# A change to a kernel

A Trainium2 kernel in raw Bass. Each change is traced through the code before it is run; then its result is given, and at the end why.

## The inputs

From the reference program:

~~~python
D_MODEL = 1024
BATCH = 1
SEQ = 512
DEPTH = 1
HY_WIDTH = 512
HY_GROUPS = 8
HY_ORDER = 2
HY_EMB = 33
HY_BANDS = (HY_EMB - 1) // 2
HY_FILT_HIDDEN = 64
HY_FAST_DECAY = 0.3
HY_SLOW_DECAY = 1.5
HY_DECAY_TARGET = 1e-2
HY_MAX_DECAY = math.log(HY_DECAY_TARGET) / HY_FAST_DECAY
HY_MIN_DECAY = math.log(HY_DECAY_TARGET) / HY_SLOW_DECAY
HY_COLS = 3 * HY_WIDTH
RW_WIDTH = 512
RW_HEAD = 64
RW_HEADS = RW_WIDTH // RW_HEAD
RW_LORA_W = 64
RW_LORA_A = 64
RW_LORA_G = 128
RW_GN_EPS = 64e-5
RW_SIZES = [RW_WIDTH, RW_WIDTH, RW_WIDTH, RW_LORA_W, RW_LORA_W, RW_LORA_A, RW_LORA_A, RW_LORA_G]
RW_OFFSETS = [sum(RW_SIZES[:i + 1]) for i in range(len(RW_SIZES) - 1)]
RW_COLS = sum(RW_SIZES)
GATE_COLS = 2 * D_MODEL
IN_COLS = HY_COLS + RW_COLS + GATE_COLS
FFN_HIDDEN = ((8 * D_MODEL + 3 * 256 - 1) // (3 * 256)) * 256
DN_ALPHA = (2.0 * DEPTH) ** 0.25
DN_BETA = (8.0 * DEPTH) ** -0.25
LN_EPS = 1e-5
DEPTH_2 = 2
N_MIXERS = 2
MLA_HEADS = 8
MLA_Q_LORA = 256
MLA_V = 128
def setup_inputs(seed=0):
    out = dict(first_inputs(seed))
    for name, value in second_inputs(seed + 1).items():
        if name != "x":
            out[name + "_2"] = value
    return out
def setup_inputs(seed=0):
    import zlib
    import numpy as np
    out = dict(_drawn_inputs(seed))
    spreads = {}
    factors = {'hy_conv_b': 8.0,
     'hy_filt_b1': 5.184,
     'hy_filt_b2': 4.902,
     'hy_filt_b3': 3.768,
     'hy_sin_freq': 8.0,
     'rw_w2': 6.246,
     'rw_a0': 8.0,
     'rw_a2': 2.994,
     'rw_k_k': 8.0,
     'rw_k_a': 6.172,
     'rw_gn_w': 8.0,
     'rw_gn_b': 8.0,
     'ln1_b': 2.724,
     'ln2_b': 2.877,
     'mla_q_norm_2': 8.0,
     'mla_kv_norm_2': 8.0,
     'hgrn_lb_logits_2': 8.0,
     'hgrn_out_norm_2': 5.924}
    for name, (base, spread) in spreads.items():
        noise = np.random.default_rng([zlib.crc32(name.encode()), seed]).standard_normal(out[name].shape)
        drawn = base * np.exp(spread * noise) if base else spread * noise
        out[name] = __import__('jax').numpy.asarray(drawn.astype(out[name].dtype))
    for name, factor in factors.items():
        out[name] = (out[name] * factor).astype(out[name].dtype)
    return out
~~~

## The kernel

This version passes the check below. Parts that the changes do not touch are left out, as marked.

~~~python
import math
from contextlib import ExitStack
import numpy as np
import concourse.bass as bass
from concourse import mybir
ALU = mybir.AluOpType
ACT = mybir.ActivationFunctionType
F32 = mybir.dt.float32
F32R = mybir.dt.float32r
I32 = mybir.dt.int32
U32 = mybir.dt.uint32
P = 128
# ... lines 13 to 51 left out
def shape_constants():
# ... lines 53 to 62 left out
    ang = (w[:, None] * f[None, :]).astype(f32)
    c["feats"] = np.ascontiguousarray(np.concatenate([t, np.cos(ang), -np.sin(ang)], axis=-1).T.astype(f32))
# ... lines 65 to 72 left out
    row, to = i[:, None] % RC, i[None, :RC]
# ... lines 74 to 103 left out
def build(nc, t, c, out):
    with ExitStack() as ctx:
# ... lines 106 to 117 left out
        def wait(eng, s, value):
            if not (isinstance(value, int) and value <= 0):
                eng.wait_ge(s, value)
# ... lines 121 to 188 left out
        def load_chunk(sp, base, i, j, src, view=None):
# ... lines 190 to 192 left out
            dst = ring[:, slot, :] if view is None else view(ring[:, slot, :])
            sp.dma_start(dst, src).then_inc(weights_in[slot], 16)
# ... lines 195 to 252 left out
        def stage_setup():
# ... lines 254 to 269 left out
            def sp(e):
# ... lines 271 to 279 left out
                for dst, name in ((ones, "ones"), (half_ones, "half_ones")):
                    e.dma_start(dst[:, :], c[name]).then_inc(params_in, 16)
# ... lines 282 to 315 left out
        def stage_hyena(params):
# ... lines 317 to 349 left out
            def sp(e):
# ... lines 351 to 354 left out
                for h in range(2):
                    at = 64 * h
                    for dst, src in ((fw[at:at + 33, 0:64], t["hy_filt_w1"][0]), (fw[half_(h), 64:128], t["hy_filt_w2"][0]),
                                     (fw[half_(h), 128:192], t["hy_filt_w3"][0]), (feats[at:at + 33, :], c["feats"])):
                        e.dma_start(dst, src).then_inc(net_in, 16)
# ... lines 360 to 375 left out
            def act(e):
                s = nc.scalar
                e.wait_ge(*params["ready"])
                for n in range(12):
# ... lines 380 to 382 left out
                    if n in (2, 4, 6):
                        e.wait_ge(f_arg, n // 2)
                        s.activation(hid, arg, ACT.Sin).then_inc(f_sin, 1)
# ... lines 386 to 519 left out
            def dve(e):
# ... lines 521 to 523 left out
                for n in range(12):
# ... lines 525 to 530 left out
                    e.sem_inc(hy_tile_free, 1)
                    if n == 3:
                        e.sem_inc(rows_ready, 1)
                    if n in (1, 3, 5):
# ... lines 535 to 538 left out
                        reduce_angle(v, link, arg, rnd)
                        e.sem_inc(f_arg, 1)
# ... lines 541 to 546 left out
                    if n in (9, 11):
# ... lines 548 to 553 left out
                        e.sem_inc(rows_ready, 1)
                odd_half = lambda ft: PS[:, 4 * ft + 2:4 * ft + 4, :]
                for ft in range(2):
# ... lines 557 to 560 left out
                    e.sem_inc(spec_read, 1)
                parity = lambda z: z.rearrange("p (m two) -> p two m", two=2)
                for o in range(2):
                    def fold(ft):
# ... lines 565 to 568 left out
                        e.sem_inc(spec_read, 1)
                    def filtered(ft):
# ... lines 571 to 574 left out
                        e.sem_inc(y_spec, 1)
# ... lines 576 to 593 left out
            def pool(e):
# ... lines 595 to 602 left out
                e.sem_inc(pool_done, 1)
            parts.append(dict(sp=sp, act=act, pe=pe, dve=dve, pool=pool, chunks=base + 12, starts=True))
        dve_count, act_count, pool_count = [0], [0], [0]
        def reduce_angle(v, link, A, R):
            link(v.tensor_scalar(R, A, 1.0 / TWO_PI, ROUND, ALU.mult, ALU.add))
            link(v.tensor_scalar(R, R, ROUND, None, ALU.subtract))
            for part in (PI_HI, PI_MID, PI_LO):
                link(v.scalar_tensor_tensor(A, R, -part, A, ALU.mult, ALU.add))
            link(v.tensor_scalar(A, A, PI_CLAMP, -PI_CLAMP, ALU.min, ALU.max))
        def stage_rwkv():
# ... lines 613 to 702 left out
            def act(e):
                s = nc.scalar
                for dst, src in ((masks, c["rw_mask"].rearrange("m p c -> p m c")), (first, c["rw_first"].rearrange("m p c -> p m c")),
# ... lines 706 to 709 left out
                    e.dma_start(dst, src).then_inc(rw_in, 16)
                front = lambda ht, k: front_act(e, ht, k)
                post = lambda ht, k: post_act(e, ht, k)
                early = lambda k: tail["high"](e, k)
# ... lines 714 to 723 left out
                for ht in range(HT):
                    for n, (bank, dst) in enumerate(zip(TURNED, (Bt[:, 0], Kt[:, 0], At[:, 0], Bt[:, 1], Kt[:, 1], At[:, 1], Vt))):
                        e.wait_ge(turned, 7 * ht + n + 1)
                        wait(e, yb_done, ht)
                        if n in (2, 5):
                            for p, src in enumerate((PS[:, bank, 0:256], PS[:, 7, 256 * (n // 5):256 * (n // 5) + 256])):
                                ins = s.activation(dst[:, :, hf_(p)], src.rearrange("p (t c) -> p t c", t=TT), ACT.Copy)
                            ins.then_inc(by_token, 1)
                        else:
                            s.activation(dst, PS[:, bank, :].rearrange("p (t c) -> p t c", t=TT), ACT.Copy).then_inc(by_token, 1)
# ... lines 734 to 1049 left out
            def front_dve(e, link, ht, k):
# ... lines 1051 to 1081 left out
                elif k == 15:
                    e.wait_ge(bonus_done, ht + 1)
                    link(v.tensor_tensor(k_, HA, v_, ALU.mult))
                    e.sem_inc(front_read, 1)
                elif k >= 16:
# ... lines 1087 to 1094 left out
                    else:
# ... lines 1096 to 1098 left out
                        e.sem_inc(chan_ready, 1)
# ... lines 1100 to 1120 left out
            def dve(e):
# ... lines 1122 to 1125 left out
                early = lambda k: tail["low"](e, k)
# ... lines 1127 to 1131 left out
                for n, tile in enumerate(order):
# ... lines 1133 to 1136 left out
                    e.sem_inc(rw_used, 1)
# ... lines 1138 to 1230 left out
        def stage_mix(tail):
# ... lines 1232 to 1357 left out
            tail.update(high=y_high, low=y_low, x_high=x_high, x_low=x_low, turn=turn, act_end=act_end, pe_end=pe_end,
# ... lines 1359 to 1477 left out
        def stage_norm(wdram, aT, kt, alpha, gsrc, bsrc, x_waits=None, starts=None, seam=None):
# ... lines 1479 to 1485 left out
            gb_in, summed, var_ready, sd_ready, normed, turned, hi, x_low = (shared(f"norm_{n}") for n in (
                "gain_in", "summed", "variance", "deviation", "normed", "turned", "hi", "low"))
# ... lines 1488 to 1509 left out
            def act(e):
# ... lines 1511 to 1514 left out
                high(e, 0)
                deviation(e, 1)
                high(e, 1)
# ... lines 1518 to 1521 left out
                high(e, 2)
                deviation(e, 3)
                high(e, 3)
# ... lines 1525 to 1528 left out
            def high(e, tt):
# ... lines 1530 to 1555 left out
            def dve(e):
                v = nc.vector
                link = Chain(e, dve_link, dve_count[0])
                def low(tt):
# ... lines 1560 to 1565 left out
                for tt in range(TT):
# ... lines 1567 to 1577 left out
                    if tt == 2:
                        low(1)
# ... lines 1580 to 1583 left out
                    if tt == 1:
                        low(0)
                low(2)
                low(3)
# ... lines 1588 to 1590 left out
            ahead.update(act_end=lambda e: None, pe_end=lambda e: None, dve_end=lambda e, link: None,
                         order=(2, 3, 0, 1), low=(after, ahead_low), base=after)
# ... lines 1593 to 1608 left out
        def stage_ffn_hidden(wg, wu, ucol, ahead):
# ... lines 1610 to 1666 left out
                    if isinstance(i, int) and i == 0:
                        continue
                    if not isinstance(i, int):
                        e.wait_ge(hid, t0 + n - 1)
                    for q in range(2):
                        columns(PS[:, 2 * h + q, :], chunk_split(e, base, i, 2 * h + q), (xhi, xlo)).then_inc(chunks_done, 1)
            def dve(e):
                v = nc.vector
                for i, h in pairs(e):
                    n = 2 * i + h
                    e.wait_ge(sig_done, t0 + n + 1)
                    v.tensor_tensor(pr[:, h, :], sg[:, h, :], PS[:, bank(i, 2 * h), :], ALU.mult).then_inc(prod, 1)
                    e.wait_ge(chunks_done, base + TAIL if isinstance(i, int) and i == 0 else base + 2 * n + 2)
                    e.wait_ge(prod, t0 + n + 1)
                    v.tensor_tensor(hv[:, h, :], pr[:, h, :], PS[:, bank(i, 2 * h + 1), :], ALU.mult).then_inc(hid_f, 1)
                    e.wait_ge(hid_hi, t0 + n + 1)
                    v.tensor_tensor(tile_of(hT[1], n), hv[:, h, :], tile_of(hT[0], n).bitcast(F32),
                                    ALU.subtract).then_inc(hid, 1)
            parts.append(dict(sp=sp, act=act, pe=pe, dve=dve, head=ahead["low"]))
            def starts(e, k, tt):
                if k == 0:
                    if tt >= 2:
                        e.wait_ge(hid, t0 + FT - 3 + tt)
                    elif tt == 0:
                        e.wait_ge(hid, t0 + FT - 2)
            return hT, starts
        def stage_mla(ahead):
            PB = 4
            oT = Area("attention", at=0, end=XT).split("attention", MH, SEQ)
            a = Area("mla")
            cT, sT = a(SEQ), a(SEQ)
            def in_place(name, *shape):
                at = a.take(shape)
                return tuple(place(f"mla_{name}{n}", at, [P, *shape], dt)[(slice(None),) * (1 + len(shape))]
                             for n, dt in (("", F32), ("_low", F32R)))
            wuq, wuq_lo = in_place("up_queries", 2, MH * (NOPE + ROPE))
            ukv_at = STAGE + a.at
            wukv, wukv_lo = in_place("up_keys_values", 2, MH * (NOPE + MV))
            cq, cq_lo = in_place("latents", 4, SEQ)
            inv_freq, swap, R, causal, eps = a(1), a(P), a(SEQ), a(P), a(1)
            def over(name, at, *shape, dt=F32):
                return place(f"mla_{name}", at, [P, *shape], dt)[(slice(None),) * (1 + len(shape))]
            pm_at, pt_at, low_at = a.take((PB, SEQ)), a.take((2, SEQ)), a.take((MH, SEQ))
            Pm, cq_hi = over("probs", pm_at, PB, SEQ), over("latents_high", pm_at, 4, SEQ, dt=F32R)
            posi = Pm[:, 0, :].bitcast(I32)
            PT, sq = over("probs_by_key", pt_at, 2, SEQ), over("latent_squares", pt_at, 2, SEQ)
            turn, turn_lo = over("turned", pt_at, 2, SEQ), over("turned_low", pt_at, 2, SEQ, dt=F32R)
            kn_lo = over("keys_low", low_at, MH, SEQ, dt=F32R)
            posf, rs_ = (over(n, low_at + k * SEQ, SEQ) for n, k in (("positions", 6), ("root", 7)))
            qn_at = a.take((MH, SEQ))
            qn_lo, wukv_hi = (over(n, qn_at, *shape, dt=F32R) for n, shape in (
                ("queries_low", (MH, SEQ)), ("up_keys_values_high", (2, MH * (NOPE + MV)))))
            qn_hi = over("queries_high", ukv_at, MH, SEQ, dt=F32R)
            wuq_hi = over("up_queries_high", STAGE, 2, MH * (NOPE + ROPE), dt=F32R)
            qs_ = over("rotary_queries_stacked", STAGE + MH * SEQ, MH, SEQ, dt=F32R)
            kn_hi = over("keys_high", a.take((MH, SEQ)), MH, SEQ, dt=F32R)
            kr, kr_lo = in_place("rotary_keys", SEQ)
            kr_hi = over("rotary_keys_high", a.take((SEQ,)), SEQ, dt=F32R)
            vt = a(TT, MH * MV)
            mx, rs = a(PB), a(PB)
            mla_w, ukv_in, trig_in, lat_step, up_hi, up_lo, q_up, rot_split, rot_in = (sem(n) for n in (
                "mla_weights_in", "rotary_columns_and_up_weights_in", "positions_in", "latent_step", "up_weights_high",
                "up_weights_low", "rotary_queries_up", "rotary_split", "rotary_stacked_in"))
            LAT = ("squares", "sums", "log", "root", "scaled", "high", "ready")
            ang, up, up_kept, up_low, rot_step = (sem(n) for n in (
                "angle_step", "up_projected", "up_kept", "up_low_kept", "rotary_step"))
            sc_done, sc_max, sc_exp, p_ready, p_turned, pt_kept, pv, pv_kept = (sem(n) for n in (
                "scores", "scores_max", "scores_exp", "probs", "probs_turned", "probs_by_key", "pv_sum", "pv_kept"))
            o_hi = sem("attention_hi")
            base = chunk[0]
            chunk[0] += 5
            wd = tiles_of(t["mla_w_dqkv_2"][0])
            SCALE = float(NOPE + ROPE) ** -0.5
            units = [(h, i) for h in range(MH) for i in range(TT)]
            KV, Q = (2, 3), (0, 1)
            items = [(kind, n) for kind in "kvq" for n in range(8)]
            rot = [kr] + [turn[:, j % 2, :] for j in range(1, 5)]
            rot_lo = [kr_lo] + [turn_lo[:, j % 2, :] for j in range(1, 5)]
            rot_hi = [kr_hi] + [qs_[:, 2 * j - 2, :] for j in range(1, 5)]
            ROT, SPLIT = ("kept", "swapped", "turned"), ("high", "low")
# ... lines 1747 to 1753 stand in the diff
                return 2 * j + SPLIT.index(name) + 1
            def lows(m):
                return min(m + 1, 8) + max(m - 15, 0)
            def lat(pair, name):
                return len(LAT) * pair + LAT.index(name) + 1
            def piece(w, g):
                at = 512 * (g if g < ROTARY else 2 if g == ROTARY else g - NOPES[0])
                return w[:, :, at:at + 512]
            def piece_high(e, g):
                w, high = (wukv, wukv_hi) if g < ROTARY else (wuq, wuq_hi)
                nc.scalar.activation(piece(high, g), piece(w, g), ACT.Copy).then_inc(up_hi, 1)
            def piece_low(e, g):
                w, high, low = (wukv, wukv_hi, wukv_lo) if g < ROTARY else (wuq, wuq_hi, wuq_lo)
                e.wait_ge(up_hi, g + 1)
                nc.gpsimd.tensor_tensor(piece(low, g), piece(w, g), piece(high, g).bitcast(F32), ALU.subtract).then_inc(up_lo, 1)
            def pool(e):
                for g in range(ROTARY):
                    piece_low(e, g)
                split_low(e, base + 4, base + 5)
                for g in (ROTARY, *NOPES):
                    piece_low(e, g)
            def sp(e):
                for j, tile in enumerate((*KV, *Q)):
                    load_chunk(e, base, 0, j, wd[:, :, tile * P:(tile + 1) * P], kview)
                kr_cols = wd[:, :, 4 * P:4 * P + ROPE]
                load_chunk(e, base, 1, 0, kr_cols, lambda s: kview(s)[:, :, 0:ROPE])
                e.dma_start(kview(ring[:, (base + 4) % SLOTS, :])[:, :, ROPE:], kr_cols).then_inc(ukv_in, 16)
                e.wait_ge(chunks_done, base)
                e.dma_start(wukv, tiles_of(t["mla_w_ukv_2"][0])).then_inc(ukv_in, 16)
                for dst, src in ((posi, t["positions_2"].broadcast_to([P, SEQ])), (inv_freq, c["inv_freq"])):
                    e.dma_start(dst, src).then_inc(trig_in, 16)
                for dst, src in ((swap, c["swap"]),
                                 *((wuq[:, k, MH * NOPE * q:MH * (NOPE + ROPE * q)].rearrange("p (h c) -> p h c", h=MH),
                                    tiles_of(t["mla_w_uq_2"][0])[:, k, :].rearrange("p (h c) -> p h c", h=MH)
                                    [:, :, NOPE * q:NOPE + ROPE * q])
                                   for k in range(2) for q in range(2))):
# ... lines 1790 to 1801 stand in the diff
                for g in range(ROTARY):
                    piece_high(e, g)
                squares(e, 0)
                nc.scalar.preload_act_table_set("natural_log_exp_and_others")
                e.wait_ge(chunks_done, base + 3)
                split_high(e, base, 1, 0)
                deviation(e, 0)
            def squares(e, pair):
                e.wait_ge(chunks_done, base + 2 * pair + 2)
                if pair:
                    e.wait_ge(lat_step, lat(0, "ready"))
                nc.scalar.activation(sq, PS[:, LATENT[pair]:LATENT[pair] + 2, :], ACT.Square).then_inc(lat_step, 1)
            def act(e):
                latent_high(e, 0, KV)
                squares(e, 1)
                e.wait_ge(chunks_done, base + 5)
                e.wait_ge(mla_w, 16 * 6)
                piece_high(e, ROTARY)
# ... lines 1820 to 1834 stand in the diff
                for n in range(len(units) + AHEAD):
                    if n in (8, 9):
                        split_high(e, base, 1, n - 7)
                    if n < len(units):
                        exponential(e, n)
                    if n >= AHEAD:
                        keep_pt(e, n - AHEAD)
                        h, i = units[n - AHEAD]
                        if i == 1 and h:
                            keep_head(e, h - 1)
                keep_head(e, MH - 1)
            def deviation(e, pair):
                e.wait_ge(ang, 1)
                e.wait_ge(lat_step, lat(pair, "sums"))
                nc.scalar.activation(rs_, PS[:, SUMS[pair], :], ACT.Ln, scale=1.0 / 256, bias=eps).then_inc(lat_step, 1)
                e.wait_ge(lat_step, lat(pair, "log"))
                nc.scalar.activation(rs_, rs_, ACT.Exp, scale=-0.5).then_inc(lat_step, 1)
            def latent_high(e, pair, tiles):
                e.wait_ge(lat_step, lat(pair, "scaled"))
                two = slice(tiles[0], tiles[1] + 1)
                nc.scalar.activation(cq_hi[:, two, :], cq[:, two, :], ACT.Copy).then_inc(lat_step, 1)
            def rotary_high(e, j):
                e.wait_ge(rot_step, part_of(j, "turned"))
                nc.scalar.activation(rot_hi[j], rot[j], ACT.Copy).then_inc(rot_split, 1)
            def keep_item(e, m):
                kind, n = items[m]
                dst = {"k": kn_hi, "q": qn_hi}[kind][:, n, :] if kind != "v" else vt[:, n // 2, (n % 2) * 512:(n % 2 + 1) * 512]
                e.wait_ge(up, m + 1)
                nc.scalar.activation(dst, PS[:, m % 4, :], ACT.Copy).then_inc(up_kept, 1)
            def exponential(e, n):
                N = (units[n][1] + 1) * P
                e.wait_ge(sc_max, n + 1)
                wait(e, p_turned, n + 1 - PB)
                nc.scalar.activation(Pm[:, n % PB, 0:N], PS[:, n % 4, 0:N], ACT.Exp, scale=SCALE, bias=mx[:, n % PB:n % PB + 1],
                                     accum_out=rs[:, n % PB:n % PB + 1]).then_inc(sc_exp, 1)
            def keep_head(e, h):
                e.wait_ge(pv, TT * (h + 1))
                nc.scalar.activation(oT[0][:, h, :], PS[:, 6 + h % 2, :], ACT.Copy).then_inc(o_hi, 1)
            def keep_pt(e, n):
                N = (units[n][1] + 1) * P
                e.wait_ge(p_turned, n + 1)
                wait(e, pv, n - 1)
                if n == 0:
                    e.wait_ge(rot_in, 48 * 4)
                nc.scalar.activation(PT[:, n % 2, 0:N], PS[:, 4 + n % 2, 0:N], ACT.Copy).then_inc(pt_kept, 1)
            def latent(q, w, first):
                wh, wl = (kview(p_) for p_ in w)
                cs = slice(first, first + HALF)
                for k in range(DT):
                    last = products(PS[:, 4 + q, cs], (wh[:, k, :], wl[:, k, :]), (xhi[:, k, cs], xlo[:, k, cs]), k == 0, k == DT - 1)
                return last
            def square_sums(e, pair):
                e.wait_ge(lat_step, lat(pair, "squares"))
                for i in range(2):
                    last = nc.tensor.matmul(PS[:, SUMS[pair], :], ones[:, :], sq[:, i, :], start=(i == 0), stop=(i == 1))
                last.then_inc(lat_step, 1)
            def up_item(e, m):
                kind, n = items[m]
                by_head = lambda w_, k: w_[:, k, :].rearrange("p (h c) -> p h c", h=MH)
                wait(e, up_kept, m - 3)
                if m > 3:
                    e.wait_ge(up_low, lows(m - 4))
                e.wait_ge(up_lo, n // 2 + 1 if kind == "k" else ROTARY if kind == "v" else NOPES[n // 4] + 1)
                for k in range(2):
                    if kind == "k":
                        lhs = tuple(by_head(w_, k)[:, n, 0:NOPE] for w_ in (wukv_hi, wukv_lo))
                        rhs = tuple(z[:, 2 + k, :] for z in (cq_hi, cq_lo))
                    elif kind == "q":
                        lhs = tuple(w_[:, k, n * NOPE:(n + 1) * NOPE] for w_ in (wuq_hi, wuq_lo))
                        rhs = tuple(z[:, k, :] for z in (cq_hi, cq_lo))
                    else:
                        lhs = tuple(z[:, 2 + k, (n // 2) * P:(n // 2 + 1) * P] for z in (cq_hi, cq_lo))
                        rhs = tuple(by_head(w_, k)[:, 4 * (n % 2):4 * (n % 2) + 4, NOPE:] for w_ in (wukv_hi, wukv_lo))
                    last = products(PS[:, m % 4, :], lhs, rhs, k == 0, k == 1)
                last.then_inc(up, 1)
            def rotary_up(e, j):
                e.wait_ge(rot_step, part_of(j - 1, "kept"))
                e.wait_ge(up_lo, ROTARY + 1)
                at = MH * NOPE + (j - 1) * P
                for k in range(2):
                    last = products(PS[:, 4, :], tuple(w_[:, k, at:at + P] for w_ in (wuq_hi, wuq_lo)),
                                    tuple(z[:, k, :] for z in (cq_hi, cq_lo)), k == 0, k == 1)
                last.then_inc(q_up, 1)
            def rotary_swap(e, j):
                e.wait_ge(rot_step, part_of(j, "kept"))
                nc.tensor.matmul(PS[:, 5, :], swap, rot[j], start=True, stop=True).then_inc(rot_step, 1)
            def scores(e, n):
                h, i = units[n]
                N, qs = (i + 1) * P, slice(i * P, (i + 1) * P)
                if i == 0:
                    e.wait_ge(rot_in, 48 * (h // 2 + 1))
                    e.wait_ge(up_kept, len(items) - MH + h + 1)
                    e.wait_ge(up_low, MH + h + 1)
                if n < 4:
                    e.wait_ge(up_kept, len(items) - 3 + n)
                    e.wait_ge(up_low, lows(len(items) - 4 + n))
                wait(e, sc_exp, n - 3)
                bank = PS[:, n % 4, 0:N]
                products(bank, (qn_hi[:, h, qs], qn_lo[:, h, qs]), (kn_hi[:, h, 0:N], kn_lo[:, h, 0:N]), True, False)
                nc.tensor.matmul(bank, qs_[:, h, qs], kr_hi[:, 0:N], start=False, stop=False)
                nc.tensor.matmul(bank, qs_[:, h, qs], kr_lo[:, 0:N], start=False, stop=True).then_inc(sc_done, 1)
            def turn_probs(e, n):
                e.wait_ge(p_ready, n + 1)
                wait(e, pt_kept, n - 1)
                for j in range(units[n][1] + 1):
                    last = nc.tensor.transpose(PS[:, 4 + n % 2, j * P:(j + 1) * P], Pm[:, n % PB, j * P:(j + 1) * P], ident[:, :])
                last.then_inc(p_turned, 1)
            def sum_values(e, n):
                h, i = units[n]
                e.wait_ge(pt_kept, n + 1)
                if i == 0:
                    wait(e, pv_kept, h - 1)
                for j in range(i + 1):
                    last = nc.tensor.matmul(PS[:, 6 + h % 2, i * P:(i + 1) * P], vt[:, j, h * MV:(h + 1) * MV],
                                            PT[:, n % 2, j * P:(j + 1) * P], start=(j == 0), stop=(j == i))
                last.then_inc(pv, 1)
            def pe(e):
# ... lines 1952 to 1958 stand in the diff
                    up_item(e, m)
                    if m == 7:
                        e.wait_ge(lat_step, lat(1, "ready"))
                    if m in UPS:
                        rotary_up(e, UPS[m])
                    if m in SWAPS:
                        rotary_swap(e, SWAPS[m])
                e.wait_ge(rot_split, split_of(0, "low"))
                for n in range(AHEAD):
                    scores(e, n)
                for n in range(len(units)):
                    if n + AHEAD < len(units):
                        scores(e, n + AHEAD)
                    turn_probs(e, n)
                    if n > 1:
                        sum_values(e, n - 2)
                sum_values(e, len(units) - 2)
                sum_values(e, len(units) - 1)
            def angles(e, link):
                v = nc.vector
                e.wait_ge(trig_in, 32)
                link(v.tensor_copy(posf, posi))
                link(v.tensor_scalar(sT, posf, inv_freq, None, ALU.mult))
                link(v.tensor_scalar(cT, sT, math.pi / 2, None, ALU.add))
                reduce_angle(v, link, sT, R)
                e.sem_inc(ang, 1)
            def scale(e, link, pair, tiles, name):
                v = nc.vector
                e.wait_ge(lat_step, lat(pair, "root"))
                for i, tile in enumerate(tiles):
                    link(v.scalar_tensor_tensor(cq[:, tile, :], PS[:, LATENT[pair] + i, :], col(name, i), rs_, ALU.mult, ALU.mult))
                e.sem_inc(lat_step, 1)
            def early(e, link):
                link(nc.vector.memset(eps, RMS_EPS))
                e.sem_inc(ang, 1)
                angles(e, link)
            def second(e, q, w):
                if q == 3:
                    square_sums(e, 0)
                return latent(q, w, HALF)
            ahead.update(first=lambda e, q, w: latent(q, w, 0), second=second, order=(0, 1, 2, 3),
                         act_end=last_split, dve_end=early)
            assert base == ahead["base"]
            def dve(e):
                v = nc.vector
                link = Chain(e, dve_link, dve_count[0])
                def low(pair, tiles):
                    two = slice(tiles[0], tiles[1] + 1)
                    e.wait_ge(lat_step, lat(pair, "high"))
                    v.tensor_tensor(cq_lo[:, two, :], cq[:, two, :], cq_hi[:, two, :].bitcast(F32), ALU.subtract).then_inc(lat_step, 1)
                def keep_part(j):
                    if j:
                        e.wait_ge(q_up, j)
                        wait(e, rot_in, 48 * (j - 2))
                    else:
                        e.wait_ge(chunks_done, base + 5)
                    v.tensor_copy(rot[j], PS[:, 4 if j else 3, :]).then_inc(rot_step, 1)
                def turn_part(j):
                    e.wait_ge(rot_step, part_of(j, "swapped"))
                    e.wait_ge(ang, 5)
                    link(v.tensor_tensor(R, sT, PS[:, 5, :], ALU.mult))
                    link(v.tensor_tensor(rot[j], rot[j], cT, ALU.mult))
                    v.tensor_tensor(rot[j], rot[j], R, ALU.add).then_inc(rot_step, 1)
                def rotary_low(j):
                    e.wait_ge(rot_split, split_of(j, "high"))
                    v.tensor_tensor(rot_lo[j], rot[j], rot_hi[j].bitcast(F32), ALU.subtract).then_inc(rot_split, 1)
                def item_low(m):
                    kind, n = items[m]
                    high, low_ = (kn_hi, kn_lo) if kind == "k" else (qn_hi, qn_lo)
                    e.wait_ge(up_kept, m + 1)
                    v.tensor_tensor(low_[:, n, :], PS[:, m % 4, :], high[:, n, :].bitcast(F32), ALU.subtract).then_inc(up_low, 1)
# ... lines 2030 to 2035 stand in the diff
                item_low(2)
# ... lines 2037 to 2048 stand in the diff
                    if n < len(units):
                        maxima(e, v, link, n)
                    if n:
                        normalise(e, v, link, n - 1)
                    if n > 2 * TT and n % TT == 1:
                        keep_low(e, n // TT - 2)
                keep_low(e, MH - 2)
                keep_low(e, MH - 1)
                dve_count[0] = link.n
            def maxima(e, v, link, n):
                i, m1 = units[n][1], mx[:, n % PB:n % PB + 1]
                e.wait_ge(sc_done, n + 1)
                wait(e, sc_exp, n + 1 - PB)
                diag = PS[:, n % 4, i * P:(i + 1) * P]
                link(v.tensor_tensor(diag, diag, causal, ALU.add))
                link(v.reduce_max(m1, PS[:, n % 4, 0:(i + 1) * P], mybir.AxisListType.X))
                v.tensor_scalar(m1, m1, -SCALE, None, ALU.mult).then_inc(sc_max, 1)
            def normalise(e, v, link, n):
                N, r1 = (units[n][1] + 1) * P, rs[:, n % PB:n % PB + 1]
                e.wait_ge(sc_exp, n + 1)
                link(v.reciprocal(r1, r1))
                v.tensor_scalar(Pm[:, n % PB, 0:N], Pm[:, n % PB, 0:N], r1, None, ALU.mult).then_inc(p_ready, 1)
            def keep_low(e, h):
                e.wait_ge(o_hi, h + 1)
                nc.vector.tensor_tensor(oT[1][:, h, :], PS[:, 6 + h % 2, :], oT[0][:, h, :].bitcast(F32),
                                        ALU.subtract).then_inc(pv_kept, 1)
            parts.append(dict(sp=sp, act=act, pe=pe, dve=dve, head=ahead["low"], pool=pool, chunks=base + 4, end=base + 5))
            return oT
        def stage_ple(layer, ahead):
            GT = DT - TAIL
            a = Area("ple")
            sg, prod = a(TT, D), a(TT, D)
            pt = a(TT, 256)
            pT = a.split(f"p{layer}_by_channel", 2, SEQ)
            held, proj = (a.split(f"ple{layer}_{n}_weights", SPLITS, D) for n in ("held", "projection"))
            p_in, p_turned, p_hi, pT_kept, sig_done, x_ready, turned, hi = (shared(f"ple_{n}") for n in (
                "p_in", "p_turned", "p_hi", "p_by_channel", "gate_sigmoid", "x_ready", "x_turned", "x_hi"))
            summed = shared("ple_summed")
            t0, GATE, PROJECTION = TT * layer, (1, 2, 3), (4, 5, 6)
            base = chunk[0]
            chunk[0] += DT + 2
            gate_rows = t["ple_w_gate_2"][layer].rearrange("(k p) c -> k p c", p=P)
            proj_rows = t["ple_w_proj_2"][layer].rearrange("(k p) c -> k p c", p=P)
            def sp(e):
                for k in range(DT + 2):
                    load_chunk(e, base, k // SLOTS, k % SLOTS, gate_rows[k] if k < DT else proj_rows[k - DT])
            def slot_of(k):
                if k >= DT:
                    return tuple(z[:, k - DT, :] for z in proj)
                if GT <= k < GT + SPLITS:
                    return tuple(z[:, k - GT, :] for z in held)
                return whi[:, (base + k) % SPLITS, :], wlo[:, (base + k) % SPLITS, :]
            def keep_weights(e, k):
                n = base + k
                e.wait_ge(weights_in[n % SLOTS], 16 * (n // SLOTS + 1))
                if k < DT:
                    e.wait_ge(chunks_done, base + max(k - GT - SPLITS, 0) + 1)
                nc.scalar.activation(slot_of(k)[0], ring[:, n % SLOTS, :], ACT.Copy).then_inc(hi_done, 1)
            def act(e):
                e.dma_start(pt, t["p_2"][layer, 0].rearrange("(t p) d -> p t d", p=P)).then_inc(p_in, 16)
                for k in range(DT, DT + 2):
                    keep_weights(e, k)
                for tt in range(TT):
                    if tt < TT - 1:
                        e.wait_ge(summed, 6 * layer + GATE[tt])
                    else:
                        e.wait_ge(chunks_done, base + DT)
                    nc.scalar.activation(sg[:, tt, :].rearrange("p (h c) -> p h c", h=2), both_banks(tt),
                                         ACT.Sigmoid).then_inc(sig_done, 1)
                    if tt == 1:
                        e.wait_ge(p_turned, layer + 1)
                        nc.scalar.activation(pT[0][:, :, :], both_banks(0), ACT.Copy).then_inc(p_hi, 1)
                for k in range(DT, DT + 2):
                    chunk_done(e, base, k // SLOTS, k % SLOTS)
                if layer == 0:
                    for tt in range(TT):
                        e.wait_ge(turned, tt + 1)
                        nc.scalar.activation(by_tile(xhi, tt), banks_of(tt), ACT.Copy).then_inc(hi, 1)
            def pool_low(g):
                for k in range(GT, DT + 2):
# ... lines 2129 to 2191 left out
            def dve(e):
# ... lines 2193 to 2197 left out
                for tt in range(TT):
# ... lines 2199 to 2205 left out
                    e.sem_inc(x_ready, 1)
# ... lines 2207 to 2217 left out
            parts.append(dict(sp=sp_last if layer else sp, act=act, pe=pe, dve=dve, head=ahead["low"], low=(base + GT, base + DT + 2, pool_low)))
# ... lines 2219 to 2222 left out
        def stage_hgrn():
# ... lines 2224 to 2283 left out
            def high(e, n):
                if n < CHUNKS + SPLITS:
                    split_high(e, base, 0, n)
            def low(e, n):
# ... lines 2288 to 2292 left out
            def act(e):
                s = nc.scalar
                for dst, src in ((levels, c["gl_level"].rearrange("m p c -> p m c")), (restart, c["restart"][1])):
                    e.dma_start(dst, src).then_inc(g_in, 16)
# ... lines 2297 to 2299 left out
                for n in range(SPLITS, 5):
                    high(e, n)
                sigmoids(e, 0)
                high(e, 5)
# ... lines 2304 to 2306 left out
                high(e, 6)
# ... lines 2308 to 2339 left out
            def act_slot(e, h, lev):
# ... lines 2341 to 2348 left out
                if lev == 1:
                    if h + 1 < GH:
                        high(e, chunk_of(h + 1, V_))
# ... lines 2352 to 2356 left out
                if lev == 2:
# ... lines 2358 to 2362 left out
                    if h + 2 <= GH:
                        high(e, chunk_of(h + 2, F_))
# ... lines 2365 to 2369 left out
                if lev == 4:
                    if h + 2 <= GH:
                        high(e, chunk_of(h + 2, Q_))
                    if h + 1 < GH:
                        values_by_channel(e, h + 1)
                if lev == 6:
                    if h + 2 < GH:
                        high(e, chunk_of(h + 2, G_))
# ... lines 2378 to 2521 left out
            def dve(e):
# ... lines 2523 to 2527 left out
                low(e, 2)
# ... lines 2529 to 2531 left out
                low(e, 3)
                low(e, 4)
# ... lines 2534 to 2537 left out
                low(e, 5)
                mult(e, 0)
                low(e, 6)
# ... lines 2541 to 2613 left out
            def dve_slot(e, h, lev):
# ... lines 2615 to 2624 left out
                if lev == 1:
                    if h + 1 < GH:
                        low(e, chunk_of(h + 1, V_))
# ... lines 2628 to 2643 left out
                if lev == 3:
                    low(e, chunk_of(h + 2, F_))
# ... lines 2646 to 2655 left out
                if lev == 5:
                    low(e, chunk_of(h + 2, Q_))
# ... lines 2658 to 2669 left out
                if lev == 6:
                    low(e, chunk_of(h + 2, G_))
# ... lines 2672 to 2721 left out
        def _(pool):
            done = 0
            for part in parts:
# ... lines 2725 to 2734 left out
                if "low" in part:
                    first, end, low = part["low"]
                    split_low(pool, done, first)
                    low(pool)
# ... lines 2739 to 2765 left out
~~~

## The check

Each version is built for the chip and then run in the instruction-level simulator with its race detector on. The run must end, and the outputs must be finite and agree with the reference within bounds. A version can fail by a data race, a semaphore race, a deadlock, NaN or inf, wrong values, a read of memory that it has not written, or a refusal by the build. The simulator fills memory that was never written with NaN and refuses most reads of bytes that still belong to an earlier tile.

## Change 1, to the kernel above

~~~diff
--- before.py
+++ after.py
@@ -1747,7 +1747,7 @@
             AHEAD = 3
             ROTARY, NOPES = 4, (5, 6)
             LATENT, SUMS = (4, 6), (0, 4)
-            HIGHS = {10: 0, 13: 1, 16: 2, 19: 3, 22: 4}
+            HIGHS = {9: 0, 12: 1, 15: 2, 18: 3, 21: 4}
             def part_of(j, name):
                 return 3 * j + ROT.index(name) + 1
             def split_of(j, name):
@@ -1790,12 +1790,14 @@
                     e.dma_start(dst, src).then_inc(mla_w, 16)
                 e.dma_start(causal, c["causal"]).then_inc(mla_w, 16)
                 for j in range(1, 5):
-                    e.wait_ge(rot_split, split_of(j, "low"))
+                    wait(e, rot_in, 48 * (j - 1))
+                    e.wait_ge(rot_split, split_of(j, "high"))
                     even, odd, low_part = (z.bitcast(F32) for z in (qs_[:, 2 * j - 2, :], qs_[:, 2 * j - 1, :], rot_lo[j]))
                     top, bottom = slice(0, 64), slice(64, 128)
                     e.dma_start(odd[bottom], even[bottom]).then_inc(rot_in, 16)
+                    e.wait_ge(rot_in, 48 * j - 32)
+                    e.wait_ge(rot_split, split_of(j, "low"))
                     e.dma_start(odd[top], low_part[bottom]).then_inc(rot_in, 16)
-                    e.wait_ge(rot_in, 48 * j - 16)
                     e.dma_start(even[bottom], low_part[top]).then_inc(rot_in, 16)
             def last_split(e):
                 e.wait_ge(ukv_in, 32)
@@ -1820,15 +1822,14 @@
                 deviation(e, 1)
                 for m in range(2):
                     keep_item(e, m)
+                e.wait_ge(ang, 3)
+                for dst in (sT, cT):
+                    nc.scalar.activation(dst, dst, ACT.Sin).then_inc(ang, 1)
                 latent_high(e, 1, Q)
                 for m in range(2, len(items)):
                     keep_item(e, m)
-                    if m == 7:
-                        e.wait_ge(ang, 3)
-                        for dst in (sT, cT):
-                            nc.scalar.activation(dst, dst, ACT.Sin).then_inc(ang, 1)
-                    if m in (8, 9):
-                        piece_high(e, NOPES[m - 8])
+                    if m in (7, 8):
+                        piece_high(e, NOPES[m - 7])
                     if m in HIGHS:
                         rotary_high(e, HIGHS[m])
                 nc.scalar.preload_act_table_set("natural_log_exp_and_others")
@@ -1952,7 +1953,7 @@
                 columns(PS[:, 3, :], chunk_split(e, base, 1, 0), (xhi, xlo)).then_inc(chunks_done, 1)
                 square_sums(e, 1)
                 e.wait_ge(mla_w, 16 * 6)
-                UPS, SWAPS = {9: 1, 12: 2, 15: 3, 18: 4}, {5: 0, 11: 1, 14: 2, 17: 3, 20: 4}
+                UPS, SWAPS = {8: 1, 11: 2, 14: 3, 17: 4}, {5: 0, 10: 1, 13: 2, 16: 3, 19: 4}
                 for m in range(len(items)):
                     if m == 3:
                         e.wait_ge(rot_step, part_of(0, "kept"))
@@ -2030,6 +2031,8 @@
                 scale(e, link, 0, KV, "mla_kv_norm_2")
                 low(0, KV)
                 keep_part(0)
+                reduce_angle(v, link, cT, R)
+                e.sem_inc(ang, 1)
                 item_low(0)
                 item_low(1)
                 scale(e, link, 1, Q, "mla_q_norm_2")
@@ -2037,12 +2040,10 @@
                 low(1, Q)
                 for m in range(3, 8):
                     item_low(m)
-                reduce_angle(v, link, cT, R)
-                e.sem_inc(ang, 1)
                 for step, j in ((turn_part, 0), (keep_part, 1), (rotary_low, 0), (turn_part, 1), (keep_part, 2), (rotary_low, 1),
-                                (turn_part, 2), (keep_part, 3), (item_low, 16), (rotary_low, 2), (item_low, 17), (turn_part, 3),
-                                (item_low, 18), (keep_part, 4), (item_low, 19), (rotary_low, 3), (item_low, 20), (turn_part, 4),
-                                (item_low, 21), (item_low, 22), (rotary_low, 4), (item_low, 23)):
+                                (turn_part, 2), (keep_part, 3), (rotary_low, 2), (item_low, 16), (turn_part, 3), (item_low, 17),
+                                (keep_part, 4), (item_low, 18), (rotary_low, 3), (item_low, 19), (turn_part, 4), (item_low, 20),
+                                (item_low, 21), (rotary_low, 4), (item_low, 22), (item_low, 23)):
                     step(j)
                 e.wait_ge(mla_w, 16 * 6)
                 for n in range(len(units) + 1):
~~~

### Trace

1. The diff, hunk by hunk.
- `HIGHS`: `rotary_high(j)` on ACT moves from m=10,13,16,19,22 to 9,12,15,18,21 (`rot_hi`, `rot_split`).
- `sp`: new waits on `rot_in` and on `rot_split` high. The first copy may now precede the low split, and copies 2 and 3 may be in flight together (`qs_`, `rot_lo`).
- `act`: the two Sin activations over `sT`, `cT` move from m=7 to just after `keep_item(1)`. `piece_high` of `NOPES` moves to m=7,8.
- `pe`: `UPS` becomes 8,11,14,17 and `SWAPS` 5,10,13,16,19 (banks 4, 5; `q_up`, `rot_step`).
- `dve`: `reduce_angle(cT, R)` and its `ang` increment move to just after `keep_part(0)`.
- `dve` list: from `rotary_low` of 2 on, the parts and items are interleaved anew.

2. SP counts on `rot_in`. For j=1 the wait value 0 is skipped. `wait_ge(rot_split, 3)` comes next, then copy 1, a wait for 48-32=16, a wait for `rot_split` 4, and copies 2 and 3 (to 48). j=2 waits 48, copies, waits 64, then ends at 96. j=4 waits 144, then 160, and ends at 192. Can increments of different DMAs satisfy one wait too early? The Trainium skill's DMA page warns that two DMAs sharing a semaphore can fill each other's count. Here copy 1 is alone above a complete 48(j-1), so 48j-32 means copy 1 landed. Every other wait is a multiple of 48: `48 * (j - 2)` in `keep_part`, `48 * (h // 2 + 1)` in `scores`, `48 * 4` in `keep_pt`. Each needs the whole group, and the next group starts only after that. No ambiguous count remains.

3. Bytes of the copies. Copy 1 reads `even[bottom]` and writes `odd[bottom]`. `even` is `rot_hi[j]`, written by `rotary_high(j)`, whose increment is the high value. `rotary_low(j)` only reads `rot_hi[j]` meanwhile, so the overlap is read against read. Copy 3 overwrites `even[bottom]`; it follows the wait for copy 1 and the wait for low, so both readers are finished. Copy 2 writes `odd[top]` from `low_part[bottom]`, and copy 3 reads `low_part[top]`: disjoint ranges, so they may overlap. `odd` is `qs_[:, 2*j-1, :]`, which no `rotary_high` writes. `wuq_hi` at `STAGE` holds 2*1536=3072 words, and `qs_` starts at `STAGE + 4096`, so the earlier copy 1 does not touch it.

4. Is `rot_split` 2j+1 met only by high(j)? `rotary_high(j)` waits `part_of(j, "turned")`. The new DVE order is turn0, keep1, low0, turn1, keep2, low1, turn2, keep3, low2, item16, turn3, item17, keep4, item18, low3, item19, turn4, item20, item21, low4, item22, item23. Each low(j) precedes turn(j+1), so the values go high0=1, low0=2, high1=3, low1=4, up to low4=10. VectorE's queue is strict FIFO by the Trainium skill's TensorE page. Beyond that, low(j) and the last add of turn(j+1) are separated by linked operations and by the wait for swap(j+1). The count is unambiguous.

5. `ang`. `early` increments once after `eps` and once at the end of `angles`, giving 2. DVE then runs `scale(0)`, `low(0)`, `keep_part(0)` and the reduction of `cT`, giving 3. The ACT Sins give 4 and 5, and `turn_part` waits 5. Does the early Sin see finished arguments? `cT` is made from unreduced `sT` in `angles`, before `reduce_angle(v, link, sT, R)`; the moved reduction precedes 3. `R` is next written in `turn_part`, later on DVE through `link`. Nothing between the old and new place reads `cT` or `sT`.

6. Can ACT wait for 3 while DVE waits for ACT? Before that increment DVE needs lat(0, "root"), lat(0, "high") and `chunks_done` base+5. The first two come from `deviation(e, 0)` and the first `latent_high`, and ACT itself has already passed base+5. `item_low(0)`, the first to need `up_kept`, comes after the increment. `scale(1)` needs the root written by `deviation(e, 1)`, before the ACT wait. Then `latent_high(e, 1, Q)` gets its "scaled", because `item_low(0)` and `item_low(1)` need only `keep_item` 0 and 1. No cycle.

7. Weights. `piece_high` at m=7,8 reads `wuq` columns 0:512 and 512:1024 after ACT's `e.wait_ge(mla_w, 16 * 6)`. Pool needs `up_hi` 6 and 7, giving `up_lo` 6 and 7. PE first needs 6 at m=16. For `rotary_up(1)` at m=8 the need is `up_lo` 5, from `piece_high(e, ROTARY)` before the item loop. Its `cq` tiles 0,1 are covered by `if m == 7: e.wait_ge(lat_step, lat(1, "ready"))`, still one trip earlier.

8. Bank 4. It held `LATENT[0]` and `SUMS[1]`. `lat(1, "ready")` comes after scaling by the root, which followed the Ln read of bank 4, so m=8 is safe. Later writes wait `part_of(j - 1, "kept")`: for j=2 that is 4, after DVE has copied bank 4.
Bank 5: swap1 at m=10 waits `rot_step` 4, and keep1 follows turn0, whose first linked operation read bank 5. The same holds at 13, 16 and 19. Banks m%4 keep their guards `up_kept` m-3 and `lows(m - 4)`.

9. Deadlock, first rounds. PE m=8 gives `q_up` 1. Swap1 at m=10 needs keep1, which needs turn0 (swap0 at m=5, `ang` 5) and `item_low(7)` (`up_kept` 8, reachable as `up` 8 was given). High0 at ACT m=9 needs `up` 10 from PE m=9 and turn0. Low0 then runs, and turn1 takes swap1. Swap2 at m=13 needs keep2: `q_up` 2 from m=11, low0 and turn1, all earlier.

10. Middle. Swap3 at m=16 needs keep3: turn2 (swap2), low1 (high1 at ACT m=12), `q_up` 3 (m=14), and `rot_in` 48, which needs only low1. ACT m=12 needs `up` 13, which PE gives at m=12. Closed.

11. Last. Swap4 at m=19 needs keep4. Before it stand low2 (high2 at ACT m=15), item16 (`up_kept` 17, from PE m=16), turn3 (swap3), item17 (`up_kept` 18, from PE m=17), `q_up` 4 (m=17) and `rot_in` 96, which needs low2. PE at m=19 has passed all of those. High3 at ACT m=18 needs turn3, which needs item16 only. PE m=20 needs `up_low` lows(16)=9, item16; m=21 needs 10; m=22 needs 11, item18 (`up_kept` 19, stored at ACT m=18 before high3); m=23 needs 12, item19, after low3. Turn4 takes swap4; high4 at ACT m=21 needs turn4, before item20. Item21 needs `up_kept` 22, stored before high4 waits. Low4, item22 and item23 follow. No circular wait.

12. Reuse of `turn`. keep3 writes slot 1 after `rot_in` 48, when the copies from `rot_lo[1]` are done; keep4 writes slot 0 after 96. `keep_pt` waits 192 before `PT` covers both. `up_low` still rises in item order 16 to 23, so `lows` and the `MH + h + 1` waits in `scores` hold. The tables: Sin and Ln/Exp sets switch around the moved Sins; the Trainium skill says a compiler pass puts a load before each activation that needs one, and the preload before the exponentials remains after the loop.

13. Weighing: nothing found fails. The riskiest new access is the early copy 1 followed by the overwrite of `even[bottom]` in copy 3, and `e.wait_ge(rot_in, 48 * j - 32)` with the leading `wait(e, rot_in, 48 * (j - 1))` closes it. The forecast is a pass.

Verdict before the run: it passes the check (chance of passing: 90 in 100).

### Result

The version passed the check. It also gave the right result on a Trainium2 chip.

## Why change 1 passed

A near version failed with a semaphore race:

~~~text
SemaphoreRace: SP (I-567) increments semaphore 212:rotary_stacked_in from 48 to 64 and is not ordered after DVE (I-17907)'s wait for it >= 48, which can be met by SP (I-564) (incremented it to 32), SP (I-565) (incremented it to 48) and also by SP (I-565) (incremented it to 48) and this update: on hardware the wait may pass after either.
~~~

From that version to this one:

~~~diff
--- before.py
+++ after.py
@@ -1791,4 +1791,5 @@
                 e.dma_start(causal, c["causal"]).then_inc(mla_w, 16)
                 for j in range(1, 5):
+                    wait(e, rot_in, 48 * (j - 1))
                     e.wait_ge(rot_split, split_of(j, "high"))
                     even, odd, low_part = (z.bitcast(F32) for z in (qs_[:, 2 * j - 2, :], qs_[:, 2 * j - 1, :], rot_lo[j]))
~~~

The weak place is `rot_in`, one semaphore raised by twelve SP copies, three per `j`. `keep_part(3)` waits for 48, meaning that the first group has landed.

In the kernel before the change, the first copy for `j`=2 waited for `split_of(2, "low")`, which is 6. `rotary_low(2)` follows `keep_part(3)` on DVE, so that wait for 48 had passed before the 48 to 64 copy was issued. Change 1 issues this copy on `split_of(2, "high")`, which is 5. ACT gives that value after `turn_part(2)` and without waiting for `keep_part(3)`, so the old protection is gone.

`wait(e, rot_in, 48 * (j - 1))` replaces it: SP issues nothing for `j`=2 until all three earlier copies have completed, so no increment of a later group can help to meet 48. The near version lacks only this line. Its message says that I-567, 48 to 64, may fill in for I-564 in DVE's wait for 48: I-565 with I-567 meets it as well as I-564 with I-565. The only printed wait of DVE for 48 on `rot_in` is that of `keep_part(3)`.

The message states the rule, and the Trainium skill's DMA page agrees: two DMAs in flight on one semaphore can satisfy a wait early. Inside a group, `e.wait_ge(rot_in, 48 * j - 32)` is met by copy 1 alone, and copies 2 and 3 are awaited only as a full multiple of 48.

The trace in hindsight. The forecast was right. Step 2 decided it: copy 1 stands alone above a complete 48(j-1), and every other wait is a multiple of 48. The recount gives 16, 64 and 160 for copy 1 at `j`=1, 2 and 4, and `lows` of 9, 10, 11 and 12 for PE at m=20 to 23.

Step 2 did not name what the old code relied on, `rotary_low(2)` coming after `keep_part(3)`. Step 13 ties the leading wait to the overwrite of `even[bottom]`; its need for `keep_part(3)`'s count is in step 2. The pass agrees with the absence of a cycle in steps 9 to 11. The deciding step 2 rests on printed lines; step 3's 1536 (`NOPE`, `ROPE`) and the `link` ordering in steps 4, 5 and 8 (`Chain`) rest on definitions that are left out.

To carry over. When a DMA that shares a completion semaphore is made to start on an earlier signal, check which wait on another engine the old signal implied. Then check that each intermediate count can be met only by the copies it is meant for.
